# A change to a kernel

A Trainium2 kernel in raw Bass. Each change is traced through the code before it is run; then its result is given, and at the end why.

## The inputs

From the reference program:

~~~python
D_MODEL = 1024
BATCH = 1
SEQ = 512
DEPTH = 2
PLE_DIM = 256
HEAD_DIM = 64
SB_WIDTH = D_MODEL // 4
SB_HEADS = SB_WIDTH // HEAD_DIM
MLA_WIDTH = D_MODEL // 2
MLA_HEADS = MLA_WIDTH // HEAD_DIM
MLA_NOPE_DIM = 64
MLA_ROPE_DIM = 32
MLA_V_DIM = HEAD_DIM
MLA_Q_RANK = 384
MLA_KV_RANK = 256
CONV_WIDTH = D_MODEL // 4
CONV_K = 3
MIX_WIDTH = SB_WIDTH + MLA_WIDTH + CONV_WIDTH
IN_SIZES = (SB_WIDTH, SB_WIDTH, SB_WIDTH,
            MLA_Q_RANK, MLA_KV_RANK, MLA_ROPE_DIM,
            CONV_WIDTH, CONV_WIDTH, CONV_WIDTH)
IN_WIDTH = sum(IN_SIZES)
D_FF = 2816
Q_BLOCK = 128
ROPE_BASE = 10000.0
EPS = 1e-6
NEG_INF = -1e30
N_HEADS_A = 12
N_KV_A = 4
IDX_HEADS = 8
IDX_DIM = 64
IDX_ROPE_DIM = 32
TOPK_MAX = 256
DIL_PATTERNS = ((128, 1), (512, 4), (2048, 16))
HEADS_PER_DIL = 4
N_MEM_HEADS = 4
MEM_TOKENS = 256
D_FF_2 = ((8 * D_MODEL // 3 + 255) // 256) * 256
BLK = 128
ROPE_THETA = 10000.0
NEG = -1e30
A_IN = sum(A_SIZES)
B_IN = sum(B_SIZES)
def setup_inputs(seed=0):
    out = dict(first_inputs(seed))
    for name, value in second_inputs(seed + 1).items():
        if name != "x":
            out[name + "_2"] = value
    return out
def setup_inputs(seed=0):
    import zlib
    import numpy as np
    out = dict(_drawn_inputs(seed))
    spreads = {}
    factors = {'g_mla_q': 6.565,
     'g_mla_kv': 4.512,
     'g_ple_pre': 3.488,
     'l0_norm_mix_2': 7.922,
     'l0_norm_mem_2': 8.0,
     'l0_norm_ffn_2': 7.766,
     'l1_norm_mix_2': 8.0,
     'l1_norm_mem_2': 22.373,
     'l1_norm_ffn_2': 21.551}
    for name, (base, spread) in spreads.items():
        noise = np.random.default_rng([zlib.crc32(name.encode()), seed]).standard_normal(out[name].shape)
        drawn = base * np.exp(spread * noise) if base else spread * noise
        out[name] = __import__('jax').numpy.asarray(drawn.astype(out[name].dtype))
    for name, factor in factors.items():
        out[name] = (out[name] * factor).astype(out[name].dtype)
    return out
~~~

## The kernel

This version passes the check below. Parts that the changes do not touch are left out, as marked.

~~~python
from contextlib import ExitStack, contextmanager
from dataclasses import dataclass
import numpy as np
import concourse.bass as bass
from concourse import mybir
P = 128
D, S, DEPTH = 1024, 512, 2
KD = D // P
QB = S // P
PLE = 256
HD = 64
FF = 2816
# ... lines 13 to 26 left out
TILES = 8
# ... lines 28 to 38 left out
RING = 4
# ... lines 40 to 57 left out
LOG_EXP = "natural_log_exp_and_others"
# ... lines 59 to 76 left out
    def full(self, s, k=1):
        self.items[s.name] = self.items.get(s.name, 0) + k
        return self._value(s) + self.credit.get(s.name, 0)
# ... lines 80 to 98 left out
def program(nc, A, trips):
# ... lines 100 to 110 left out
    KB, LINE = 1024, 128
    X = sb("X", [P, KD, S])
# ... lines 113 to 119 left out
    YSS = sb("YSS", [P, S])
# ... lines 121 to 146 left out
    raw = [sb(f"raw{j}", [P, TILES * P], offset=o) for j, o in enumerate(slot_at)]
    WL = [sb(f"WL{j}", [P, TILES * P], F32R, offset=o) for j, o in enumerate(slot_at)]
    WH = [sb(f"WH{j}", [P, TILES * P], F32R, offset=o + 4 * KB) for j, o in enumerate(slot_at)]
# ... lines 150 to 201 left out
    PA, PB, PC, PD = (ctx.enter_context(nc.psum_tensor(f"ps{x}", [P, 2, S], F32)) for x in "ABCD")
# ... lines 203 to 205 left out
    def sem(name, start=0):
        credit[name] = start
        return ctx.enter_context(nc.semaphore(name))
    landed = [sem(f"w_landed{j}") for j in range(RING + 4)]
    a_in, c_in, b_in, a2_in, d_in, ac_in = map(sem, ("a_in", "c_in", "b_in", "a2_in", "d_in", "ac_in"))
    sum_ready, part_hi, part_lo, part_used = map(sem, ("sum_ready", "part_hi", "part_lo", "part_used"))
    seeded, left_read, quad_scaled, quad_silu, quad_done = map(sem, ("seeded", "left_read", "quad_scaled", "quad_silu", "quad_done"))
# ... lines 213 to 219 stand in the diff
    vec_in, cf_in, consts_in = sem("vec_in"), sem("cf_in"), sem("consts_in")
    consts_ok = sem("consts_ok")
    dve_step = sem("dve_step")
    act_step = sem("act_step")
    x_ready, x_held = sem("x_ready"), sem("x_held")
    hh_ready, hl_ready = sem("hh_ready"), sem("hl_ready")
# ... lines 226 to 231 left out
    half_out, half_sq, half_ms, half_ry = map(sem, ("half_out", "half_sq", "half_ms", "half_ry"))
    half_x, half_hh, half_hl = map(sem, ("half_x", "half_hh", "half_hl"))
    gs_ready, sg_ready, hidh_ready, hid_ready = map(sem, ("gs_ready", "sg_ready", "hidh_ready", "hid_ready"))
# ... lines 235 to 238 left out
    z_ready, zl_ready, zsp_ready, e_ready, w_ready = map(sem, ("z_ready", "zl_ready", "zsp_ready", "e_ready", "w_ready"))
# ... lines 240 to 247 left out
    s_ready, nm_ready, p_exp, p_norm, pt_ready, pv_done = map(sem, ("s_ready", "nm_ready", "p_exp", "p_norm", "pt_ready", "pv_done"))
# ... lines 249 to 252 left out
    xm_ready, x_got, x_taken, xd_ready, xe_ready = map(sem, ("xm_ready", "x_got", "x_taken", "xd_ready", "xe_ready"))
# ... lines 254 to 319 left out
    index_weight_bank = PB[:, 0]
    logit_bank = lambda i: (PB, PC)[i % 4 // 2][:, i % 2]
# ... lines 322 to 338 left out
        if b is None:
            return t[which][:, c], bank
        return t[which][:, c:c + 3, b * P:(b + 1) * P], bank[:, 0:3 * P].rearrange("p (c n) -> p c n", c=3)
    def ended_group(which, pairs_done):
        ends = [g[0] for g in out_groups(which)]
# ... lines 344 to 350 stand in the diff
        return (PA, PB)[(pair + (which == "mla")) % 2]
    def score_bank(which, i):
        return score_banks(which, i // 2)[:, i % 2]
    def probs(which, i):
        if which == "mem_dil":
# ... lines 356 to 386 left out
        if which in ("mem_dsa", "mem_dil"):
# ... lines 388 to 393 left out
    PART_SLOTS = (8, 0, 1, 9, 2, 10, 3)
# ... lines 395 to 410 left out
    em_bank = lambda m: (PA if m < 2 else PB)[:, m % 2]
    ple_bank = lambda g: (PC, PA, PB, PC)[g // 2][:, g % 2]
    gate_bank = lambda m: (PA[:, 0], PA[:, 1], PC[:, 0])[m % 3]
    up_bank = lambda m: (PB[:, 0], PB[:, 1], PC[:, 1])[m % 3]
    mix_bank = lambda p: (PB, PC)[p // 2][:, p % 2] if p < 4 else PA[:, p % 2]
    gate_square = lambda m: YSS[:] if m == 0 else SQ[:, 1] if m == KD - 1 else MS_X
# ... lines 417 to 420 left out
    sb_bank = lambda i: (PB, PA)[i // 2 % 2][:, i % 2, 0:sb_w(SB_UNITS[i][1])]
# ... lines 422 to 426 left out
    def _(sp):
        n = Counts(sp, credit, trips)
        turn = 0
        def load(j, lag, into=landed):
            v = n.room(piece_used)
            sp.wait_ge(piece_used, v + (AHEAD - lag))
            sp.dma_start(raw[j][:], A["w"][bass.ds(v - 1, 1)].rearrange("a p n -> p (a n)")).then_inc(into[j], 16)
        def ring(pieces, lag=RING):
            nonlocal turn
            for _ in range(pieces):
                load(turn % RING, lag)
                turn += 1
        def rounds(pieces):
            with n.loop(pieces // RING):
                ring(RING)
        def border():
            ring(RING)
            load(RING, RING + 1)
            load(RING + 1, RING + 2)
# ... lines 446 to 456 stand in the diff
                load(SPARE, 3)
                used = (2, 3, 5)
            else:
                ring(RING + 2)
                load(SPARE, RING)
# ... lines 462 to 464 left out
            a, c, b, a2 = (raw[slots[i]][:] for i in (0, 1, 3, 4))
            v = n.room(pair_index)
            sp.wait_ge(piece_used, plain + used[0])
            part(a, v, 0, a_in)
            sp.wait_ge(piece_used, plain + used[1])
            part(c, v, 1, c_in)
            sp.wait_ge(piece_used, plain + used[2])
# ... lines 472 to 474 left out
            with n.loop(PAIRS - 1):
                v = n.room(pair_index)
                sp.wait_ge(part_used, n.full(part_used))
                part(a, v, 0, a_in)
                sp.wait_ge(part_lo, n.full(part_lo, 4))
                n.full(part_lo, PRODUCTS - 4)
                part(DX, v, 2, d_in)
                sp.wait_ge(part_used, n.full(part_used))
                part(c, v, 1, c_in)
                sp.wait_ge(part_used, n.full(part_used, 2))
                part(b, v, 3, b_in)
                sp.wait_ge(part_used, n.full(part_used))
# ... lines 487 to 489 left out
            turn = 0
            for j, products in enumerate((2, 1, 2, 2)):
                sp.wait_ge(part_used, n.full(part_used, products))
                sp.nop(nofuse=True)
                load(j, RING, down_in)
# ... lines 495 to 502 stand in the diff
            rounds(KD)
            ffn()
            border()
        border()
        rounds(8)
        rounds(4 + KD)
        ffn(False)
        rounds(IN_DIL + 4 + KD // 2)
        ffn(False)
        for k in range(KD):
            sp.wait_ge(yb_ready, DEPTH * KD + k + 1)
            sp.dma_start(A["out"][k], Y[:, k]).then_inc(out_done, 16)
        sp.wait_ge(out_done, 16 * KD)
    @block.gpsimd
    def _(pool):
        n = Counts(pool, credit, trips)
        pool.memset(zero[:], 0.0).then_inc(w_hi, 1)
        pool.wait_ge(w_hi, n.full(w_hi))
        turn = 0
        def split(j, tiles):
            w = tiles * P
            pool.wait_ge(landed[j], n.full(landed[j], 16))
            pool.tensor_tensor(WH[j][:, 0:w], raw[j][:, 0:w], zero[:, 0:1].broadcast_to([P, w]), ALU.subtract).then_inc(w_hi, 1)
            pool.wait_ge(w_hi, n.full(w_hi))
            pool.tensor_tensor(WL[j][:, 0:w], raw[j][:, 0:w], WH[j][:, 0:w], ALU.subtract).then_inc(w_split, 1)
        def ring(pieces, tiles=TILES):
            nonlocal turn
            for _ in range(pieces):
                split(turn % RING, tiles)
                turn += 1
        def rounds(pieces, tiles=TILES):
            with n.loop(pieces // RING):
                ring(RING, tiles)
        def border():
            ring(RING)
            pool.wait_ge(hl_ready, n.full(hl_ready, 6))
            n.full(hl_ready, 2)
            split(RING, TILES)
            split(RING + 1, TILES)
        def add_to(slot, v, j, s):
            pool.dma_start(raw[slot][:], A["ws"][bass.ds((v - 1) * 4 + j, 1)].rearrange("a p n -> p (a n)"), accum_op=ALU.add).then_inc(s, 16)
        def sums(slots, first):
# ... lines 545 to 547 left out
            pool.tensor_tensor(raw[slots[1]][:], raw[slots[1]][:], DX, ALU.add).then_inc(sum_ready, 1)
            pool.wait_ge(sum_ready, n.full(sum_ready))
            if not first:
                pool.wait_ge(part_used, n.full(part_used, 3))
            pool.wait_ge(a_in, n.full(a_in, 16))
            pool.tensor_tensor(raw[slots[2]][:], raw[slots[1]][:], raw[slots[0]][:], ALU.add).then_inc(sum_ready, 1)
            pool.wait_ge(sum_ready, n.full(sum_ready))
            if not first:
                pool.wait_ge(part_used, n.full(part_used, 3))
                n.full(part_used)
            pool.wait_ge(b_in, n.full(b_in, 16))
            pool.tensor_tensor(raw[slots[5]][:], raw[slots[2]][:], raw[slots[3]][:], ALU.add).then_inc(sum_ready, 1)
            n.full(sum_ready)
# ... lines 561 to 571 stand in the diff
                split(SPARE + 1, TILES)
                split(RING - 1, TILES)
                split(SPARE, TILES)
                pool.wait_ge(piece_used, n.full(piece_used, 4))
                n.full(piece_used, FFN_PIECES - 4)
            else:
                n.full(hl_ready, KD)
                ring(RING + 2)
                split(SPARE, TILES)
                split(SPARE + 1, TILES)
                pool.wait_ge(piece_used, n.full(piece_used, 6))
                n.full(piece_used, FFN_PIECES - 6)
            sums(slots, True)
            with n.loop(PAIRS - 1):
# ... lines 586 to 593 stand in the diff
            rounds(KD)
            n.full(piece_used, IN_A + MH + KD)
            ffn()
            n.full(piece_used, 2 + KD)
            ring(RING)
            split(RING, TILES)
            split(RING + 1, TILES)
            n.full(hl_ready, KD)
            ring(RING)
        border()
        rounds(12)
        pool.wait_ge(ch_ready, n.now(ch_ready) + DEPTH * (KQ + KKV) + KD)
        for half in (slice(0, 4), slice(4, 8)):
            pool.tensor_tensor(NL[:, half], NRAW[:, half], NH[:, half], ALU.subtract).then_inc(cl_ready, 4)
        rounds(8)
        for j, pair in enumerate(pairs_of("dsa")):
# ... lines 610 to 614 left out
        ffn(False)
        n.full(hl_ready, KD)
        rounds(IN_DIL + 4 + KD // 2)
        n.full(piece_used, IN_DIL + 4 + KD // 2)
        ffn(False)
    @block.tensor
    def _(pe):
        n = Counts(pe, credit, trips)
        pe.sem_inc(piece_used, AHEAD)
        taken = 0
        def next_slot():
            nonlocal taken
            taken += 1
            return (taken - 1) % RING
        def piece(slot, out, hi, lo, tiles, start=True, stop=True, cols=(0, P), first_tile=0, done=piece_used):
# ... lines 630 to 636 left out
        def chunk_high(slot, out, k, skip=False):
            w = slice(k * P, (k + 1) * P)
            pe.matmul(out, WH[slot][:, w], HH[:, k], start=k == 0, stop=False, skip_group_check=skip)
            pe.matmul(out, WL[slot][:, w], HH[:, k], start=False, stop=False, skip_group_check=skip)
        def chunk_low(slot, out, k, skip=False):
            mm = pe.matmul(out, WH[slot][:, k * P:(k + 1) * P], HL[:, k], start=False, stop=k == KD - 1, skip_group_check=skip)
            if k == KD - 1:
                mm.then_inc(piece_used, 1)
# ... lines 645 to 648 left out
        def first_four(outs, fill=0):
            four = [(next_slot(), out) for out in outs]
            keep_clock(outs[0], fill)
            def fourth(k):
                if k == 0:
                    pe.wait_ge(w_split, n.full(w_split))
# ... lines 655 to 657 left out
            pe.wait_ge(w_split, n.full(w_split, 3))
            for k in range(KD):
                pe.wait_ge(hh_ready, n.full(hh_ready))
# ... lines 661 to 664 left out
                pe.wait_ge(hl_ready, n.full(hl_ready))
# ... lines 666 to 672 left out
        def first_four_by_halves(outs):
# ... lines 674 to 676 left out
            def fourth(k):
                if k == 0:
                    pe.wait_ge(w_split, n.full(w_split))
                chunk_high(slot, out, k, True)
                chunk_low(slot, out, k, True)
            pe.wait_ge(w_split, n.full(w_split, 2))
# ... lines 683 to 688 left out
            pe.wait_ge(hh_ready, n.full(hh_ready))
# ... lines 690 to 692 left out
            pe.wait_ge(hl_ready, n.full(hl_ready))
            for s, o in two:
                chunk_low(s, o, 0, True)
            pe.wait_ge(hh_ready, n.full(hh_ready))
            for s, o in two:
                half_chunk(s, o, 1, 1)
            pe.wait_ge(w_split, n.full(w_split))
# ... lines 700 to 703 left out
            pe.wait_ge(hl_ready, n.full(hl_ready))
            for s, o in two + third:
                chunk_low(s, o, 1, True)
            for k in range(2, KD):
                pe.wait_ge(hh_ready, n.full(hh_ready))
                for s, o in two + third:
                    chunk_high(s, o, k, True)
                if k >= 4:
                    fourth(2 * k - 8)
                pe.wait_ge(hl_ready, n.full(hl_ready))
                for s, o in two + third:
                    chunk_low(s, o, k, True)
                if k >= 4:
                    fourth(2 * k - 7)
        def first_two_by_chunk(outs):
            two = [(next_slot(), out) for out in outs]
            pe.wait_ge(w_split, n.full(w_split, 2))
            for k in range(KD):
                pe.wait_ge(hh_ready, n.full(hh_ready))
                for slot, out in two:
                    chunk_high(slot, out, k)
                pe.wait_ge(hl_ready, n.full(hl_ready))
                for slot, out in two:
                    chunk_low(slot, out, k)
        def whole(out, slot=None):
            slot = next_slot() if slot is None else slot
            pe.wait_ge(w_split, n.full(w_split))
            piece(slot, out, HH, HL, KD)
        def whole_around_mean_square(out, slot):
            pe.wait_ge(w_split, n.full(w_split))
            piece(slot, out, HH, HL, KD // 2, stop=False, done=None)
            mean_square_x()
            piece(slot, out, HH[:, KD // 2:], HL[:, KD // 2:], KD // 2, start=False, first_tile=KD // 2)
        def mean_square_x():
            pe.wait_ge(cf_in, 16)
# ... lines 739 to 753 stand in the diff
                pe.wait_ge(part_lo, n.full(part_lo, 2 if i == 3 else 1))
            slot = slots[i]
            for half in range(2):
                o = out[:, tokens_of(half)]
                for k in range(HALF_K):
                    w = slice((half * HALF_K + k) * P, (half * HALF_K + k + 1) * P)
                    pe.matmul(o, WH[slot][:, w], hi[:, k], start=start and half == 0 and k == 0, stop=False, skip_group_check=True)
                    pe.matmul(o, WL[slot][:, w], hi[:, k], start=False, stop=False, skip_group_check=True)
                    mm = pe.matmul(o, WH[slot][:, w], lo[:, k], start=False, stop=half == 1 and k == HALF_K - 1, skip_group_check=True)
            mm.then_inc(part_used, 1)
        def pair(p, slots, first=False):
            def sums_split():
                if first:
# ... lines 767 to 770 left out
            product(0, slots, b0, True, HH[:, near, t0], HL[:, near, t0])
            sums_split()
            product(1, slots, b1, True, TH[0], TL[0])
            pe.wait_ge(seeded, n.full(seeded))
            sums_split()
            product(2, slots, b2, False, TH[1], TL[1])
            product(3, slots, b0, False, HH[:, far, t0], HL[:, far, t0])
            pe.wait_ge(seeded, n.full(seeded, 2))
            sums_split()
            product(4, slots, b2, False, TH[2], TL[2])
            product(5, slots, b3, False, HH[:, far, t1], HL[:, far, t1])
            pe.wait_ge(left_read, n.full(left_read))
            sums_split()
            product(6, slots, b2, False, TH[3], TL[3])
        def ffn(normed=True, first=False, after_heads=False, by_halves=False):
            nonlocal taken
            slots = PART_SLOTS
            assert taken % RING == 0
            if normed:
                outs = (gate_bank(0), up_bank(0), gate_bank(1), up_bank(1))
# ... lines 791 to 841 left out
            for m in range(KD):
# ... lines 843 to 845 left out
                if m >= EARLY_M + 2:
                    pe.wait_ge(out_free if normed else x_ready, room)
# ... lines 848 to 860 left out
        def half_piece(slot, half, hi, lo, order, start=True, stop=True, mean_square=False, late={}):
# ... lines 862 to 881 left out
        def embed_and_gates():
# ... lines 883 to 889 left out
            def third_gate(k):
                if k == 0:
                    pe.wait_ge(w_split, n.full(w_split))
# ... lines 893 to 898 left out
            pe.wait_ge(w_split, n.full(w_split, 2))
# ... lines 900 to 905 left out
            pe.wait_ge(w_split, n.full(w_split, 2))
            for k in range(KD):
                pe.wait_ge(hh_ready, n.full(hh_ready))
# ... lines 909 to 912 left out
                pe.wait_ge(hl_ready, n.full(hl_ready))
# ... lines 914 to 972 left out
        def stick_breaking_and_latent_heads():
# ... lines 974 to 1003 left out
            def latent_pieces(m):
# ... lines 1005 to 1011 left out
                pe.wait_ge(w_split, n.full(w_split))
# ... lines 1013 to 1052 left out
        def turn(which):
# ... lines 1054 to 1056 left out
        def rotate(ropes, first=0):
# ... lines 1058 to 1120 left out
        def attend(which, last_sums=None):
# ... lines 1122 to 1197 left out
        def heads_piece(which, slot, out, first_tile=0, done=piece_used):
# ... lines 1199 to 1207 left out
        def out_projection(which, normed=True):
            pe.wait_ge(pt_done, n.now(pt_done))
            if not normed:
                with n.loop(KD // 4):
                    for j in range(4):
                        output_room(normed)
                        pe.wait_ge(w_split, n.full(w_split))
                        heads_piece(which, next_slot(), PC[:, j % 2])
                return
            for m in range(KD - 1):
                output_room(normed)
                pe.wait_ge(w_split, n.full(w_split))
                heads_piece(which, next_slot(), PC[:, m % 2])
            output_room(normed)
            pe.wait_ge(w_split, n.full(w_split))
# ... lines 1223 to 1228 left out
        def next_piece(p, between=()):
            pe.wait_ge(pj_done, n.room(pj_done))
            pe.wait_ge(w_split, n.full(w_split))
# ... lines 1232 to 1305 left out
        def memory_heads():
            pe.wait_ge(ch_ready, n.full(ch_ready, KD))
            pe.wait_ge(cl_ready, n.full(cl_ready, KD))
            for c in range(4):
                pe.wait_ge(pj_done, n.room(pj_done))
                pe.wait_ge(w_split, n.full(w_split))
                piece(next_slot(), PA[:, c % 2, 0:MEM], NH, NL, KD)
        for layer in range(DEPTH):
# ... lines 1314 to 1323 left out
            keep_clock(PA[:, 0], BORDER_FILL)
            mean_square_y()
            n.full(x_ready, KD)
        for kind in ("dsa", "dil"):
# ... lines 1328 to 1341 left out
            else:
                pe.wait_ge(pt_done, n.now(pt_done))
                for m in range(KD):
                    output_room(False)
                    if m % 2 == 0:
                        pe.wait_ge(w_split, n.full(w_split))
                        held = next_slot()
                    heads_piece("dil", held, PC[:, m % 2], 4 * (m % 2), piece_used if m % 2 else part_done)
            ffn(False)
        mean_square_x()
    @block.scalar
    def _(act):
        n = Counts(act, credit, trips)
        def load(dst, src, s):
            act.dma_start(dst, src).then_inc(s, 16)
# ... lines 1357 to 1363 stand in the diff
        def tables_for(what):
            act.nop(nofuse=True)
            if what == LOG_EXP:
                act.preload_act_table_set(what)
            else:
                act.preload_act_table(what)
# ... lines 1370 to 1373 left out
        def embed(m):
            done = piece_used if m % 4 == 3 else part_done
            act.wait_ge(done, n.full(done))
            act.activation(PROJ[:, m], em_bank(m), ACT.Copy).then_inc(em_done, 1)
        def full(k, gain):
            act.activation(BF[:, k], X[:, k], ACT.Copy, scale=gain(k)).then_inc(bf_ready, 1)
        def pre_norm(gain, embedding=False, plain=False, before_ffn=False, down_high=None):
            for k in range(KD):
# ... lines 1382 to 1384 left out
                if gain is not None:
                    act.activation(HH[:, k], X[:, k], ACT.Copy, scale=gain(k)).then_inc(hh_ready, 1)
                if plain and 3 <= k:
                    act.wait_ge(qs_taken, n.full(qs_taken))
                act.activation(x_square(k) if plain else Y[:, k], X[:, k], ACT.Square).then_inc(xs_ready, 1)
# ... lines 1390 to 1397 left out
        def input_norm(gain):
            for k in range(KD):
                if k % 2 == 0:
                    act.wait_ge(x_in[k // 2], 16)
                if k >= 4:
                    act.wait_ge(hl_ready, k - 3)
                act.activation(x_bank(k), X[:, k], ACT.Copy).then_inc(x_held, 1)
                act.activation(HH[:, k], X[:, k], ACT.Copy, scale=gain(k)).then_inc(hh_ready, 1)
            for k in range(KD):
                act.activation(Y[:, k], X[:, k], ACT.Square).then_inc(xs_ready, 1)
# ... lines 1408 to 1411 left out
        def residual_by_halves(gain, pieces, before_ffn=False):
            first, second = tokens_of(0), tokens_of(1)
            def high_half(k, tokens, s):
                act.activation(HH[:, k, tokens], X[:, k, tokens], ACT.Copy, scale=gain(k)).then_inc(s, 1)
            def square(k):
                act.activation(Y[:, k], X[:, k], ACT.Square).then_inc(xs_ready, 1)
# ... lines 1418 to 1421 left out
            act.activation(SQ[:, 1, second], LAST[1], ACT.Square).then_inc(ysq_ready, 1)
# ... lines 1423 to 1428 left out
            act.activation(Y[:, KD - 1, second], LAST[1], ACT.Copy).then_inc(out_free, 1)
# ... lines 1430 to 1433 left out
            for k in range(2, KD):
                act.wait_ge(x_ready, n.full(x_ready))
                act.activation(HH[:, k], X[:, k], ACT.Copy, scale=gain(k)).then_inc(hh_ready, 1)
# ... lines 1437 to 1458 left out
        def ffn(normed=True, layer=None):
            tables_for(ACT.Silu)
            slots = PART_SLOTS
# ... lines 1462 to 1464 left out
            def high(i):
# ... lines 1466 to 1470 left out
                act.activation(WH[slots[i]][:], DX if i == 6 else raw[slots[i]][:], ACT.Copy).then_inc(part_hi, 1)
# ... lines 1472 to 1475 left out
            def hidden_high(to):
                nonlocal hidden_made
                for t in range(hidden_made, to):
                    if t == 12:
                        act.wait_ge(quad_done, n.now(quad_done))
                    act.activation(HIDH[:, t], HID[:, t], ACT.Copy).then_inc(hidh_ready, 1)
                hidden_made = max(hidden_made, to)
            def down_high(to):
                nonlocal down_made
                for q in range(down_made, to):
                    j, w = q % RING, DOWN_TILES[q] * P
                    act.wait_ge(down_in[j], n.full(down_in[j], 16))
                    act.activation(WH[j][:, 0:w], raw[j][:, 0:w], ACT.Copy).then_inc(down_hi, 1)
                down_made = to
            def sums_high(i, made):
                act.wait_ge(tf_ready, n.now(tf_ready) + made)
                act.activation(TH[i][:], TF[i][:], ACT.Copy).then_inc(th_ready, 1)
            def pair(p, first=False, last=False):
                b0, b1, b2, b3 = pair_banks(p)
                if first:
                    act.wait_ge(piece_used, n.now(piece_used) + LAST_PLAIN_OF_RING(normed))
# ... lines 1497 to 1503 left out
                act.activation(b2, b0, ACT.Copy).then_inc(seeded, 1)
# ... lines 1505 to 1510 left out
                act.activation(DS[:], b1, ACT.Copy).then_inc(seeded, 1)
# ... lines 1512 to 1517 left out
                act.activation(b3, b2, ACT.Copy).then_inc(seeded, 1)
# ... lines 1519 to 1552 left out
            if layer is not None:
# ... lines 1554 to 1556 left out
                act.activation(PH[:], PRAW[:], ACT.Copy).then_inc(p_ready, 1)
# ... lines 1558 to 1580 left out
        def outputs(pieces, early_bank=None, down_high=None, by_halves=False):
            for m in range(KD):
# ... lines 1583 to 1599 left out
                act.activation(Y[:, m], bank, ACT.Copy).then_inc(out_free, 1)
# ... lines 1601 to 1603 left out
        def to_token(tokens, v):
# ... lines 1605 to 1607 left out
            act.activation(dst, bank, ACT.Copy).then_inc(vt_done, 1)
# ... lines 1609 to 1623 left out
        def dil_weigh():
            used_base, turns = n.now(pv_done), 0
            for j in range(len(DIL_PAIRS) + 2):
                if j < len(DIL_PAIRS):
                    if j >= 4:
                        act.wait_ge(pv_done, used_base + j - 3)
                    for g, m in groups(len(dil_turns(j))):
                        at = dil_turned_at(j, g)
                        act.wait_ge(pt_ready, n.full(pt_ready))
                        act.activation(PRT["dil"][:, at:at + m * P], dil_turn_bank(turns)[:, 0:m * P], ACT.Copy).then_inc(pt_done, 1)
                        turns += 1
                if j >= 2 and (j - 1) % 4 == 0:
                    c = (j - 2) // 4
                    act.wait_ge(pv_done, used_base + j - 1)
                    act.activation(OH["dil"][:, c], PD[:, c], ACT.Copy).then_inc(oh_ready, 1)
            n.full(pv_done, len(DIL_PAIRS))
        def stick_breaking():
# ... lines 1641 to 1654 left out
            for u in range(len(SB_PAIRS) + 1):
# ... lines 1656 to 1660 left out
                if u % 2 == 0 and u < MH:
                    act.wait_ge(vt_ready, n.full(vt_ready))
                    act.activation(v_list("mla")[u // 2][1], latent_value_bank(u // 2).rearrange("p (b c) -> p b c", c=P),
                                   ACT.Copy).then_inc(vt_done, 1)
        def last_sums():
            act.wait_ge(sbo_ready, n.full(sbo_ready))
            for c in range(2):
                act.activation(HH[:, c], PD[:, c], ACT.Copy).then_inc(oh_ready, 1)
            for c in range(2):
                act.wait_ge(cv_ready, n.full(cv_ready))
                act.activation(HH[:, 6 + c], T[:, c], ACT.Copy).then_inc(oh_ready, 1)
        def attend(which):
# ... lines 1673 to 1678 left out
            def exponentials(j):
                for x, row in enumerate(pairs[j]):
# ... lines 1681 to 1685 left out
            def copy_turned(j):
                nonlocal turns
                slots = turned_slots(which)
                if j >= slots:
                    act.wait_ge(pv_done, used_base + j - slots + 1)
                if which == "mla" and j == 1:
                    act.wait_ge(ol_ready, low_base + 4)
                for g, m in groups(pair_blocks(pairs[j])):
                    at = j % slots * 2 * S + g * P
                    act.wait_ge(pt_ready, n.full(pt_ready))
                    act.activation(PRT[which][:, at:at + m * P], PC[:, turns % 2, 0:m * P], ACT.Copy).then_inc(pt_done, 1)
                    turns += 1
            for j in range(len(pairs) + late + weighed_late):
# ... lines 1699 to 1705 left out
                    copy_turned(j - late)
                finished = j - late - weighed_late + 1
                group = ended_group(which, finished)
                if group is not None:
                    act.wait_ge(pv_done, used_base + finished)
# ... lines 1711 to 1716 stand in the diff
        for at_layer[0] in range(DEPTH):
            ffn()
            residual_by_halves(lambda k: v_col(V_PRE_MIX + k), 3)
            n.full(piece_used, IN_A)
            act.wait_ge(pj_done, n.full(pj_done, 6))
            squares([PROJ[:, C_CQ + c] for c in range(KQ)], MS_Y, QR, RY, extra=1.0)
            squares([PROJ[:, C_CQ + KQ + c] for c in range(KKV)], MS_X, KVR, YSS)
            for c in range(KQ + KKV):
                act.activation(CH[:, c], PROJ[:, C_CQ + c], ACT.Copy, scale=v_col(V_MQ + c)).then_inc(ch_ready, 1)
# ... lines 1726 to 1732 left out
            ffn(layer=at_layer[0])
            residual(lambda k: v_col(V_PRE_PLE + k), embedding=True)
            n.full(piece_used, KD)
            tables_for(ACT.Sigmoid)
# ... lines 1737 to 1748 left out
            tables_for(LOG_EXP)
            residual(lambda k: v_col(V_NEXT + k), before_ffn=at_layer[0] + 1 < DEPTH)
        for kind in ("dsa", "dil"):
# ... lines 1752 to 1759 left out
            def memory_high(k):
                gain = w_col((W_MEM0 if kind == "dsa" else W_MEM1) + k)
                if kind == "dsa":
                    act.activation(NRAW[:, k], NRAW[:, k], ACT.Copy, scale=gain).then_inc(act_step, 1)
                    act.wait_ge(act_step, n.full(act_step))
                    act.activation(NH[:, k], NRAW[:, k], ACT.Copy).then_inc(ch_ready, 1)
                else:
                    act.activation(NH[:, k], NRAW[:, k], ACT.Copy, scale=gain).then_inc(ch_ready, 1)
            if kind == "dsa":
                act.wait_ge(vt_ready, n.full(vt_ready))
                act.activation(WIT[:], index_weight_bank.rearrange("p (b c) -> p b c", c=P)[:, :, 0:IDXH],
                               ACT.Copy, scale=float(IDXH ** -0.5 * HD ** -0.5)).then_inc(vt_done, 1)
# ... lines 1772 to 1793 left out
    def _(dve):
        n = Counts(dve, credit, trips)
        for s in (pj_done, rot_done, lr_used):
            dve.sem_inc(s, credit[s.name])
        dve.sem_inc(sq_used, 2)
        dve.sem_inc(pt_done, 2)
# ... lines 1800 to 1803 left out
        def low_part(k, gain):
            dve.wait_ge(hh_ready, n.full(hh_ready))
            dve.scalar_tensor_tensor(out=HL[:, k], in0=X[:, k], scalar=gain(k), in1=HH[:, k],
                                     op0=ALU.mult, op1=ALU.subtract).then_inc(hl_ready, 1)
            n.full(hl_ready)
        def residual(post, gain):
            dve.wait_ge(ry_ready, n.full(ry_ready))
            for k in range(KD):
# ... lines 1812 to 1819 left out
                dve.tensor_tensor(X[:, k], X[:, k], MS_X, ALU.add).then_inc(x_ready, 1)
# ... lines 1821 to 1827 left out
        def residual_by_halves(post, gain, scratch):
# ... lines 1829 to 1833 left out
            def added(k, half, s):
                tokens = tokens_of(half)
                dve.wait_ge(dve_step, n.now(dve_step))
                dve.tensor_tensor(X[:, k, tokens], X[:, k, tokens], scratch[:, tokens], ALU.add).then_inc(s, 1)
                n.full(s)
            def low_half(half, made, s):
                tokens = tokens_of(half)
                dve.wait_ge(made, n.full(made))
                dve.scalar_tensor_tensor(out=HL[:, 0, tokens], in0=X[:, 0, tokens], scalar=gain(0), in1=HH[:, 0, tokens],
                                         op0=ALU.mult, op1=ALU.subtract).then_inc(s, 1)
# ... lines 1844 to 1860 left out
            for k in range(2, KD):
# ... lines 1862 to 1869 left out
                dve.tensor_tensor(X[:, k], X[:, k], scratch, ALU.add).then_inc(x_ready, 1)
# ... lines 1871 to 1887 left out
        def plain_residual(per, gain, early_bank=None, down_low=None):
# ... lines 1889 to 1904 left out
            for m in range(KD):
# ... lines 1906 to 1915 left out
                dve.tensor_tensor(X[:, m], X[:, m], bank, ALU.add).then_inc(x_ready, 1)
# ... lines 1917 to 1920 left out
        def add_squares(m):
            dve.wait_ge(ysq_ready, n.full(ysq_ready, 2 if m == 1 else 1))
            dve.tensor_tensor(YSS[:], SQ[:, 0] if m == 1 else YSS[:], SQ[:, m % 2], ALU.add).then_inc(yss_step, 1)
            dve.wait_ge(yss_step, n.full(yss_step))
        def ffn(normed=True, embedding=False):
            dve.wait_ge(rs_ready, n.full(rs_ready))
            slots = PART_SLOTS
# ... lines 1928 to 1949 left out
            def sums_low(i):
                dve.wait_ge(tf_ready, n.now(tf_ready))
                dve.wait_ge(th_ready, n.full(th_ready))
                dve.tensor_tensor(TL[i][:], TF[i][:], TH[i][:], ALU.subtract).then_inc(tl_ready, 1)
            def low(i):
# ... lines 1955 to 1957 left out
                dve.tensor_tensor(WL[slots[i]][:], DX if i == 6 else raw[slots[i]][:], WH[slots[i]][:], ALU.subtract).then_inc(part_lo, 1)
# ... lines 1959 to 2129 left out
        def low_of(src, c, which="mla"):
            dve.wait_ge(oh_ready, n.full(oh_ready))
            dve.tensor_tensor(OL[which][:, c], src, OH[which][:, c], ALU.subtract).then_inc(ol_ready, 1)
# ... lines 2133 to 2151 left out
        def turn(ropes, bank=None, first=0):
# ... lines 2153 to 2160 left out
        def latent_low(c):
            dve.wait_ge(ch_ready, n.full(ch_ready))
            dve.scalar_tensor_tensor(out=CL[:, c], in0=PROJ[:, C_CQ + c], scalar=v_col(V_MQ + c), in1=CH[:, c],
                                     op0=ALU.mult, op1=ALU.subtract).then_inc(cl_ready, 1)
        def attend(which, steps=None):
# ... lines 2166 to 2186 left out
            for j in range(len(pairs) + late + weighed_late):
# ... lines 2188 to 2198 left out
                if group is not None:
# ... lines 2200 to 2202 left out
                    dve.tensor_tensor(low, bank, high, ALU.subtract).then_inc(ol_ready, 1)
# ... lines 2204 to 2235 left out
        def dil_differences():
            dve.sem_inc(x_taken, 1)
            step(dve.tensor_tensor(XN[:], ST[:, :, 0], XT[:, :, 0], ALU.min))
            dve.tensor_tensor(XD[:, 0], XN[:], ST[:, :, 0], ALU.subtract)
            dve.tensor_tensor(XD[:, 1], XN[:], XT[:, :, 0], ALU.subtract).then_inc(xd_ready, 1)
# ... lines 2241 to 2279 left out
        def memory_low(kind, some=range(KD)):
            for k in some:
                dve.wait_ge(ch_ready, n.full(ch_ready))
                dve.scalar_tensor_tensor(out=NL[:, k], in0=NRAW[:, k], scalar=w_col((W_MEM0 if kind == "dsa" else W_MEM1) + k),
                                         in1=NH[:, k], op0=ALU.mult, op1=ALU.subtract).then_inc(cl_ready, 1)
        def take_memory(c):
# ... lines 2286 to 2288 left out
            dve.tensor_tensor(KVM[:, c], PA[:, c % 2, 0:MEM], YSS[:, 0:MEM], ALU.mult).then_inc(pj_done, 1)
# ... lines 2290 to 2318 left out
        def selection_steps(count):
            nonlocal selected
            for _ in range(min(count, len(SELECTION) - selected)):
                selection_step(*SELECTION[selected])
                selected += 1
        def angle(inv, tab, t):
            x, y = ARG[:, 0], ARG[:, 1]
            quarter, shift = ((0.25, np.pi / 2), (0.0, 0.0))[t]
            step(dve.tensor_scalar(x, POSF[:], w_col(W_INV + inv), None, ALU.mult))
            step(dve.tensor_scalar(y, x, 1.0 / TWO_PI, quarter, ALU.mult, ALU.add))
            step(dve.tensor_scalar(y, y, ROUND, None, ALU.add))
            step(dve.tensor_scalar(y, y, ROUND, None, ALU.subtract))
            for part in (PI_A, PI_B, PI_C):
                step(dve.scalar_tensor_tensor(out=x, in0=y, scalar=-part, in1=x, op0=ALU.mult, op1=ALU.add))
# ... lines 2333 to 2339 stand in the diff
            dve.wait_ge(hh_ready, n.full(hh_ready))
            dve.scalar_tensor_tensor(out=HL[:, k], in0=x_bank(k), scalar=w_col(W_FIRST + k), in1=HH[:, k],
                                     op0=ALU.mult, op1=ALU.subtract).then_inc(hl_ready, 1)
            n.full(hl_ready)
        sum_squares()
# ... lines 2345 to 2351 left out
        for layer in range(DEPTH):
            post = VALL[:, layer * NV:layer * NV + 2 * KD]
            step(dve.tensor_scalar(post, post, 0.5, None, ALU.mult))
        for at_layer[0] in range(DEPTH):
            ffn()
# ... lines 2357 to 2364 left out
            residual_by_halves(V_POST_MIX, lambda k: v_col(V_PRE2 + k), SCRATCH["ffn"])
            ffn(embedding=True)
# ... lines 2367 to 2372 left out
            for m in range(KD + 1):
# ... lines 2374 to 2383 left out
                if m >= 3:
                    dve.wait_ge(ysq_ready, n.full(ysq_ready, 2 if m == 3 else 1))
                    dve.tensor_tensor(YSS[:], YSS[:], gate_square(m - 2), ALU.add).then_inc(yss_step, 1)
# ... lines 2387 to 2489 left out
def weight_stream(a):
# ... lines 2491 to 2500 left out
    def ffn(gate, up, down):
        nonlocal ffns
        for m in range(PLAIN):
            put(tiles(gate, m))
            put(tiles(up, m))
        for p in range(PAIRS):
            m = PLAIN + p
            for j, (block, k) in enumerate(((m, 0), (m + PAIRS, 0), (m + PAIRS, HALF_K), (m, HALF_K))):
                for half, w in enumerate((gate, up)):
                    pairs[ffns, p, j, :, half * HALF_K:(half + 1) * HALF_K] = tiles(w, block)[:, k:k + HALF_K]
        ffns += 1
        early = [tiles(down, m) for m in range(EARLY_M)]
        for ks in [(0,)] + [(k, k + 1) for k in range(1, KF - 1, 2)] + [(KF - 1,)]:
            put(*[t[:, k:k + 1] for k in ks for t in early])
        for m in range(EARLY_M, KD):
            t = tiles(down, m)
            for q in range(3):
                put(t[:, 8 * q:8 * q + DOWN[q]])
# ... lines 2519 to 2596 left out
def build(nc, arrays, trips):
    A = {k: nc.dram_tensor(f"in_{k}", v.shape, mybir.dt.from_np(v.dtype), kind="ExternalInput").ap() for k, v in arrays.items()}
    A["out"] = nc.dram_tensor("out_0", (KD, P, S), F32, kind="ExternalOutput").ap()
# ... lines 2600 to 2605 left out
    for _ in range(2):
# ... lines 2607 to 2611 left out
~~~

## The check

Each version is built for the chip and then run in the instruction-level simulator with its race detector on. The run must end, and the outputs must be finite and agree with the reference within bounds. A version can fail by a data race, a semaphore race, a deadlock, NaN or inf, wrong values, a read of memory that it has not written, or a refusal by the build. The simulator fills memory that was never written with NaN and refuses most reads of bytes that still belong to an earlier tile.

## Change 1, to the kernel above

~~~diff
--- before.py
+++ after.py
@@ -213,7 +213,7 @@
     down_in = [sem(f"down_in{j}") for j in range(RING)]
     down_hi, down_lo = sem("down_hi"), sem("down_lo")
     bf_ready, tf_ready, th_ready, tl_ready = map(sem, ("bf_ready", "tf_ready", "th_ready", "tl_ready"))
-    w_hi = sem("w_hi")
+    w_hi, warm, first_hi, first_lo = map(sem, ("w_hi", "warm", "first_hi", "first_lo"))
     w_split = sem("w_split")
     piece_used = sem("piece_used", AHEAD)
     x_in = [sem(f"x_in{k}") for k in range(4)]
@@ -344,7 +344,7 @@
         return ends.index(pairs_done) if pairs_done in ends else None
     def ahead_of(which):
         return 2, 3, 1 if which == "mla" else 2
-    BORDER_FILL = 3 * S
+    BORDER_FILL, WARM = 3 * S, 4
     START_FILL = {"dsa": 2 * S}
     EXCHANGE_FILL = 2 * S
     def score_banks(which, pair):
@@ -446,11 +446,17 @@
             ring(RING, RING + 2)
         def part(to, v, j, s):
             sp.dma_start(to, A["ws"][bass.ds((v - 1) * 4 + j, 1)].rearrange("a p n -> p (a n)")).then_inc(s, 16)
-        def ffn(normed=True):
+        def ffn(normed=True, first=False):
             nonlocal turn
             slots = PART_SLOTS
             if normed:
-                ring(RING)
+                if first:
+                    ring(1)
+                    for k in (2, 6):
+                        sp.dma_start(X[:, k:k + 2], A["x"][:, k:k + 2]).then_inc(x_in[k // 2], 16)
+                    ring(RING - 1)
+                else:
+                    ring(RING)
                 load(SPARE, RING + 1)
                 load(SPARE + 1, RING + 2)
                 load(RING - 1, 3)
@@ -495,8 +501,8 @@
             with n.loop(DOWN_PIECES // RING - 1):
                 for j in range(RING):
                     load(j, RING, down_in)
-        for _ in range(DEPTH):
-            ffn()
+        for layer in range(DEPTH):
+            ffn(first=layer == 0)
             border()
             rounds(8)
             rounds(MH)
@@ -561,11 +567,14 @@
             pool.wait_ge(a2_in, n.full(a2_in, 16))
             add_to(slots[4], v, 1, ac_in)
             n.full(ac_in, 16)
-        def ffn(normed=True):
+        def ffn(normed=True, first=False):
             nonlocal turn
             slots = PART_SLOTS
             if normed:
-                ring(RING)
+                if first:
+                    n.full(landed[0], 16)
+                    turn = 1
+                ring(RING - turn)
                 pool.wait_ge(hl_ready, n.full(hl_ready, 6))
                 n.full(hl_ready, 2)
                 split(SPARE, TILES)
@@ -586,8 +595,8 @@
                 sums(slots, False)
             n.full(part_used, PRODUCTS)
             turn = 0
-        for _ in range(DEPTH):
-            ffn()
+        for layer in range(DEPTH):
+            ffn(first=layer == 0)
             border()
             rounds(12)
             rounds(MH, KQ + KKV)
@@ -739,15 +748,30 @@
             pe.wait_ge(xsum_ready, n.full(xsum_ready))
             pe.matmul(MS_X, onen, Y[:, 0], start=True, stop=True).then_inc(xms_ready, 1)
         def first_by_piece(outs):
-            for i, out in enumerate(outs):
-                slot = next_slot()
+            slots = [next_slot() for _ in outs]
+            def second(k):
+                if k == 0:
+                    pe.wait_ge(w_split, n.full(w_split))
+                chunk_high(slots[1], outs[1], k)
+                chunk_low(slots[1], outs[1], k)
+            pe.wait_ge(warm, 1)
+            for _ in range(WARM):
+                pe.matmul(PB[:, 1], YSS[:, 0:P], YSS[:], start=True, stop=True)
+            pe.wait_ge(first_lo, 1)
+            pe.wait_ge(w_split, n.full(w_split))
+            for k in range(KD):
+                pe.wait_ge(hh_ready, n.full(hh_ready))
+                chunk_high(slots[0], outs[0], k)
+                if k >= 3:
+                    second(k - 3)
+                pe.wait_ge(hl_ready, n.full(hl_ready))
+                chunk_low(slots[0], outs[0], k)
+            for k in range(KD - 3, KD):
+                second(k)
+            for slot, out in zip(slots[2:], outs[2:]):
                 pe.wait_ge(w_split, n.full(w_split))
                 for k in range(KD):
-                    if i == 0:
-                        pe.wait_ge(hh_ready, n.full(hh_ready))
                     chunk_high(slot, out, k)
-                    if i == 0:
-                        pe.wait_ge(hl_ready, n.full(hl_ready))
                     chunk_low(slot, out, k)
         def product(i, slots, out, start, hi, lo):
             if i != 6:
@@ -1357,7 +1381,7 @@
         act.sem_inc(out_free, 2)
         act.sem_inc(vt_done, 2)
         load(VALL[:], A["vec"], vec_in)
-        for k in range(0, KD, 2):
+        for k in (0, 4):
             load(X[:, k:k + 2], A["x"][:, k:k + 2], x_in[k // 2])
         load(cf[:], A["cf"], cf_in)
         load(MRAW[:], A["mask"], consts_in)
@@ -1711,6 +1735,9 @@
                     out, bank = heads_out(OH, PD[:, group % 2], which, group)
                     act.activation(out, bank, ACT.Copy).then_inc(oh_ready, 1)
             n.full(pv_done, len(pairs))
+        tables_for(LOG_EXP)
+        act.wait_ge(landed[0], n.full(landed[0], 16))
+        act.activation(WH[0][:], raw[0][:], ACT.Copy).then_inc(first_hi, 1)
         act.wait_ge(vec_in, 16)
         act.wait_ge(consts_ok, 1)
         input_norm(lambda k: w_col(W_FIRST + k))
@@ -2333,7 +2360,11 @@
             step(dve.tensor_scalar(x, x, float(shift), 3.14159250, ALU.add, ALU.min))
             dve.tensor_scalar(tab[:, t], x, -3.14159250, None, ALU.max).then_inc(tab_arg, 1)
             dve.wait_ge(tab_arg, n.full(tab_arg))
+        dve.memset(YSS[:], 0.0).then_inc(warm, 1)
         dve.memset(epsc[:], EPS).then_inc(consts_ok, 1)
+        dve.wait_ge(first_hi, 1)
+        dve.tensor_tensor(WL[0][:], raw[0][:], WH[0][:], ALU.subtract).then_inc(first_lo, 1)
+        dve.sem_inc(w_split, 1)
         dve.wait_ge(vec_in, 16)
         for k in range(KD):
             dve.wait_ge(x_held, n.full(x_held))
~~~

### Trace

1. Hunks in order.
   - Semaphores `warm`, `first_hi` and `first_lo` are added.
   - `WARM = 4` is added.
   - SP `ffn` takes `first`. Layer 0 issues `ring(1)`, two loads of X (chunks 2-3 and 6-7, on `x_in[1]` and `x_in[3]`), then `ring(3)`. The SP layer loop passes `first`.
   - Pool `ffn` takes `first`: it counts `landed[0]`, sets `turn = 1` and calls `ring(RING - turn)`. The Pool layer loop passes `first`.
   - PE `first_by_piece` gains four warm matmuls into `PB[:, 1]`, a `first_lo` wait, and an interleaving of slots 0 and 1.
   - ACT issues only X loads 0 and 4, then writes `WH[0]` and increments `first_hi`.
   - DVE clears YSS (`warm`), writes `WL[0]` (`first_lo`) and runs `sem_inc(w_split, 1)`.

2. X loads: does each chunk still have one loader and one signal? ACT loads k=0 (`x_in[0]`) and k=4 (`x_in[2]`). SP loads k=2 (`x_in[1]`) and k=6 (`x_in[3]`). `input_norm` waits `x_in[k // 2]` for 16 at k = 0, 2, 4, 6. Each semaphore gets one DMA of 16, and the Trainium skill's DMA page says the full 16 means all data landed. Closed.

3. Start-up cycle: can the new waits block each other? SP's first load needs only the `piece_used` credit from `pe.sem_inc(piece_used, AHEAD)`. ACT waits `landed[0]` for 16, writes `WH[0]`, and only then waits `consts_ok`. DVE sets `warm` and `consts_ok` before waiting `first_hi`. PE waits `warm`, then `first_lo`. The chain is SP, ACT, DVE, PE, with no edge back. Closed.

4. Slot 0 bytes: `raw[0]` and `WL[0]` share offset o, and `WH[0]` is 4 KiB above it. ACT reads raw after `landed[0]`. DVE waits `first_hi` before `WL[0] = raw[0] - WH[0]`, elementwise in place. PE reads both after `first_lo`, which is attached to that tensor_tensor. The next load into slot 0 waits on `piece_used`, which PE raises at the end of the piece. Data ordering of slot 0 closes through `first_lo`.

5. Warm matmuls: YSS is memset whole, [128, 512] fp32, and `warm` rides on the memset. The output is 512 fp32, one bank. `PB[:, 1]` is `up_bank(1)`, which is `outs[3]`; its real piece comes later on PE with `start=k == 0`, so it overwrites. The lines defining `x_bank` are left out, so overlap with ACT's copies there cannot be checked. Nothing printed contradicts the use.

6. Interleaving: at k=3, `second(0)` runs; at k=7, `second(4)`; the tail runs `second(5..7)`. `second(k - 3)` uses HH and HL chunks already waited for. Slot 0 raises `piece_used` at k=7, before slot 1 finishes in the tail, so slots free in order. `outs[0]` is `PA[:, 0]` and `outs[1]` is `PB[:, 0]`, so the two open groups lie in different banks. Closed.

7. Who raises `w_split`? Pool does, on the last op of every `split`. With `first`, its initial split is slot 1, gated by `zero` and `landed[1]`. DVE now also raises it: `dve.sem_inc(w_split, 1)`, gated on DVE's `first_hi` wait. No printed line orders Pool's split of slot 1 against this increment: Pool does not wait on `first_hi` or `first_lo`, and DVE does not wait on Pool.

8. Which waits see that? PE's first `pe.wait_ge(w_split, n.full(w_split))` asks for 1. If Pool is early, Pool's increment meets it; if DVE is early, DVE's does. Is the data safe? Slot 0 is covered by `first_lo`. The next wait, in `second(0)`, asks for 2: any two of {DVE, slot 1, slot 2, slot 3} include slot 1, because Pool is in order. If Pool runs ahead, 2 may come from slots 1 and 2. The bytes are therefore safe, yet the value 1 can be met by either of two unordered increments from different engines, and so can 2, 3 and 4 in their makeup. `first_lo` orders PE behind the tensor_tensor, but not behind the sequencer's `sem_inc` and not behind Pool. This stays open as a semaphore race at the first weight wait.

9. Pool `ring(RING - turn)` in the calls without `first`: is `turn` zero there? `ring` adds 1 per traced piece, and `turn` is cleared only at the end of `ffn`. In layer 0 after the first call, `border()` gives 4, `rounds(12)` gives at least 4 more, `rounds(MH, KQ + KKV)` another 4, and `rounds(KD)` another 4. If a loop body is traced once, `turn` is 16 at the second `ffn()`. `RING - turn` is then -12 and `range(-12)` is empty, where the old `ring(RING)` made four splits.

10. What follows from that? Pool skips the splits of slots 0 to 3 and goes on to wait `hl_ready`, then runs `split(SPARE)` and `split(SPARE + 1)`. SP still issues `ring(RING)` and the two spare loads. A PE path waiting for 2 on `w_split` could be met by the spare splits. PE would then read `WL[0]`, the bytes of `raw[0]`, with no waiter on that `landed[0]` increment. Otherwise the total runs four short and PE waits for ever. Either way the second call is broken on every schedule. Layer 1's first call has the same nonzero `turn`.

11. First call at layer 0: `turn` is 0 beforehand and is set to 1, so `ring(3)` splits slots 1, 2, 3. With DVE's increment, `w_split` reaches 4 as PE counts. The count agrees, so the fault of step 9 appears only after the first feed-forward.

12. Weighing. Two faults stand: the unordered Pool and DVE increments of `w_split`, met at PE's first weight wait, and the empty split ring at the second feed-forward, which would bring unordered reads or a stall. The first is met earliest, and its waits fit a semaphore race exactly. The forecast is a failure, most likely reported as a semaphore race on `w_split`, with a data race or a deadlock from the missing splits as the alternatives.

Verdict before the run: it fails with a semaphore race (chance of passing: 3 in 100).

### Result

The version failed with a semaphore race.

~~~text
SemaphoreRace: Pool (I-1609) increments semaphore 137:w_split from 1 to 2 and is not ordered after PE (I-2722)'s wait for it >= 1, which can be met by DVE (I-23188) (incremented it to 1) and also by this update: on hardware the wait may pass after either.
~~~

## Trying a fix

Steps 7 and 8 found it: DVE (I-23188) meets PE (I-2722)'s `w_split` wait for 1, and Pool (I-1609)'s 1-to-2 increment follows neither. `first_lo` already covers slot 0, so only Pool should count there. Step 9's `RING - turn` is mended too.

~~~diff
--- before.py
+++ after.py
@@ -575,5 +575,5 @@
                     n.full(landed[0], 16)
                     turn = 1
-                ring(RING - turn)
+                ring(RING - turn % RING)
                 pool.wait_ge(hl_ready, n.full(hl_ready, 6))
                 n.full(hl_ready, 2)
@@ -759,5 +759,4 @@
                 pe.matmul(PB[:, 1], YSS[:, 0:P], YSS[:], start=True, stop=True)
             pe.wait_ge(first_lo, 1)
-            pe.wait_ge(w_split, n.full(w_split))
             for k in range(KD):
                 pe.wait_ge(hh_ready, n.full(hh_ready))
@@ -2365,5 +2364,4 @@
         dve.wait_ge(first_hi, 1)
         dve.tensor_tensor(WL[0][:], raw[0][:], WH[0][:], ALU.subtract).then_inc(first_lo, 1)
-        dve.sem_inc(w_split, 1)
         dve.wait_ge(vec_in, 16)
         for k in range(KD):
~~~

Only Pool then raises `w_split`, in order. Its first three increments match PE's waits for slots 1, 2 and 3, and slot 0 goes by `first_lo` alone. `turn % RING` is 1 in the first call and 0 in later ones, giving three and four splits. The risk is a left-out line on another engine that counts `w_split` with the extra one, or a left-out use of YSS or `PB[:, 1]`. Passing is likely. Chance of passing: 86 in 100.

The patched version passed the check.

The pass confirms that `w_split` needs no increment for slot 0 once PE's matching wait is gone, and that no left-out line needed the old total; the patched version was not run on a chip. The patch cures the fault for the check, adds no order and keeps the change whole. `ring(RING - turn % RING)` gives three splits and then four by the code, but no run tested that hunk alone.

## Why change 1 failed

The rule that decides it: an increment that a wait did not count, but that can meet the wait in place of one it counted, is safe only when it is ordered after that wait, or after the increments which the wait counted. The checker's message applies it to two engines that share one semaphore. Before the change every increment of `w_split` that PE counted here came from Pool's in-order `split`.

By the code the reported pair would not spoil a chip's data. Slot 0 is held by `first_lo`. Of the first four increments, any two include slot 1's split, any three include slot 2's as well, and the wait for 4 needs them all.

The second fault has its own rule: a count taken from a running counter holds only where the counter has the value that the line assumes. At the second feed-forward `RING - turn` is 4 - 16 = -12, so four splits would be left out. No run showed what that empty ring would have done.

On a chip. Only the checker objects to this; by the code and the pages no harm to the result on a chip follows (not run).

The trace in hindsight. Steps 7 and 8 decided it and match the message. Step 8 errs in "so can 2, 3 and 4 in their makeup": each has a single makeup, DVE plus slot 1 for 2, slots 1 and 2 for 3, and slots 1, 2 and 3 for 4, because PE comes to these waits only after waits on `hl_ready`, which DVE raises after its `sem_inc`, and Pool's splits count in order. Step 10 errs in "Layer 1's first call has the same nonzero `turn`": two rings since the reset give 8, so the range is -4, still empty. The fault of steps 9 and 10 is real in the code, its outcome not run, and the patched version lacks it. Step 5 left `x_bank` open on left-out lines; the patched version keeps the warm matmuls and passes, so the checker accepts them.

To carry over. When a change moves one piece of a counted stream to another engine, check for each wait on the shared semaphore that every increment it did not count is ordered after the wait or after the increments it counted, even if the total still agrees. Where a trip count is computed from a running counter, evaluate it at every later call.
